# A change to a kernel

A Trainium2 kernel in Tile for eight cores. Each change is traced through the code before it is run; then its result is given, and at the end why.

## The inputs

From the reference program:

~~~python
D_MODEL = 1024
BATCH = 1
SEQ = 128
DEPTH = 2
DEC_BATCH = 1
DEC_SEQ = 512
PAST_LEN = 128
GRID_W = 64
HEAD_DIM = 64
N_HEADS = 8
N_KV_HEADS = 2
GROUP = N_HEADS // N_KV_HEADS
ATTN_W = N_HEADS * HEAD_DIM
KV_W = N_KV_HEADS * HEAD_DIM
WINDOW = 128
BLOCK = 128
HY_W = 512
FILT_EMB = 33
FILT_BANDS = (FILT_EMB - 1) // 2
FILT_HIDDEN = 64
D_FF = 2816
CONV_W = 3
ROPE_BASE = 10000.0
LN_EPS = 1e-5
DEEPNORM_ALPHA = (2 * DEPTH) ** 0.25
DEEPNORM_BETA = (8 * DEPTH) ** -0.25
IN_COLS = ATTN_W + 2 * KV_W + 3 * HY_W + 2 * D_MODEL
SPLITS = [ATTN_W, ATTN_W + KV_W, ATTN_W + 2 * KV_W, ATTN_W + 2 * KV_W + 3 * HY_W,
          ATTN_W + 2 * KV_W + 3 * HY_W + D_MODEL]
kernel_name = 'hybrid_dit_swa_hyena_deepnorm_step'
~~~

The reference program's inputs, by name, type and shape, before any split over the cores:

~~~text
x_prompt: bfloat16 [1, 128, 1024]
x_sample: bfloat16 [1, 512, 1024]
cache_k: bfloat16 [1, 2, 128, 2, 64]
cache_v: bfloat16 [1, 2, 128, 2, 64]
c: bfloat16 [1, 1024]
c_ctx: bfloat16 [1024]
w_ada: bfloat16 [2, 1024, 6144]
b_ada: bfloat16 [2, 6144]
w_in: bfloat16 [2, 1024, 4352]
attn_sink: bfloat16 [2, 8]
hy_conv_w: bfloat16 [2, 3, 1536]
hy_conv_b: bfloat16 [2, 1536]
filt_w1: bfloat16 [2, 33, 64]
filt_b1: bfloat16 [2, 64]
filt_freq1: bfloat16 [2, 64]
filt_w2: bfloat16 [2, 64, 64]
filt_b2: bfloat16 [2, 64]
filt_freq2: bfloat16 [2, 64]
filt_w3: bfloat16 [2, 64, 1024]
hy_bias: bfloat16 [2, 512]
w_pa: bfloat16 [2, 512, 1024]
w_pb: bfloat16 [2, 512, 1024]
w_out: bfloat16 [2, 1024, 1024]
ln1_g: bfloat16 [2, 1024]
ln1_b: bfloat16 [2, 1024]
w_up: bfloat16 [2, 1024, 5632]
ffn_conv_w: bfloat16 [2, 3, 2816]
ffn_conv_b: bfloat16 [2, 2816]
w_down: bfloat16 [2, 2816, 1024]
ln2_g: bfloat16 [2, 1024]
ln2_b: bfloat16 [2, 1024]
~~~

## The kernel

This version passes the check below. Parts that the changes do not touch are left out, as marked.

~~~python
import math
import numpy as np
import concourse.bass as bass
from concourse import mybir
BF = mybir.dt.bfloat16
F32 = mybir.dt.float32
I32 = mybir.dt.int32
AF = mybir.ActivationFunctionType
OP = mybir.AluOpType
AX = mybir.AxisListType
import ml_dtypes
BF_NP = ml_dtypes.bfloat16
# ... lines 13 to 35 left out
def _tables():
    t = {}
    t["ident"] = np.eye(128).astype(BF_NP)
    sel = np.zeros((4, 2, 128), np.float32)
    sel[2:4, 0] = 1.0
    sel[0, 1] = 1.0
    t["sel"] = sel.astype(BF_NP)
# ... lines 43 to 68 left out
    C, S = dft(512)
# ... lines 70 to 106 left out
UCH = [(0, 384), (384, 640)]
DCH = [(0, 383), (383, 640)]
# ... lines 109 to 113 left out
def kernel(tc, ins, outs):
# ... lines 115 to 118 left out
    mm_ = nc.tensor.matmul
    V = nc.vector
    S = nc.scalar
# ... lines 122 to 124 left out
    with es:
        P1 = es.enter_context(tc.sbuf_pool(name="p1", bufs=1))
        P2 = es.enter_context(tc.sbuf_pool(name="p2", bufs=2))
        PW = es.enter_context(tc.sbuf_pool(name="pw", bufs=1))
        PA = es.enter_context(tc.sbuf_pool(name="pa", bufs=2))
# ... lines 130 to 157 left out
        cst = {}
        def load_const(nm, shape, view, dt=BF):
            t = P1.tile(shape, dt, name="c_" + nm)
            dma(t[:], view)
            cst[nm] = t
# ... lines 163 to 174 left out
        def vrow(r, n, w0, w1, src):
            t, o = (vb1, 0) if r < 8 else (vb2, 8)
            dma(t[2 * (r - o):2 * (r - o) + 2 * n, w0:w1], src, nc.gpsimd)
# ... lines 178 to 214 left out
        def load_win_c(l, t, cols):
            src = ins["w_in"][l].rearrange("(k p) n -> p k n", p=128)
            for o, off in cols:
                dma(t[:, :, o:o + 64], src[:, :, bass.ds(off, 64)])
        def load_win_r(l, t):
            load_win_c(l, t, ((128, pid * 64 + 1280), (192, pid * 64 + 768), (0, kvh * 64 + 512), (64, pid * 64)))
        def load_win_b(l, t):
            src = ins["w_in"][l].rearrange("(k p) n -> p k n", p=128)
            dma(t[:, :, 384:512], src[:, :, bass.ds(pid * 128 + 2304, 128)])
            dma(t[:, :, 512:640], src[:, :, bass.ds(pid * 128 + 3328, 128)])
# ... lines 225 to 233 left out
        for j, nm in enumerate(("filt_b1", "filt_freq1", "filt_b2", "filt_freq2")):
# ... lines 235 to 237 left out
        V.tensor_tensor(out=cT[:, 2:4, :], in0=cF[:], in1=cT[:, 0:2, :], op=OP.subtract)
# ... lines 239 to 243 left out
        for c in (2, 8):
            V.tensor_scalar(out=vta[:, c:c + 2], in0=vta[:, c:c + 2], scalar1=1.0, scalar2=None, op0=OP.add)
        V.tensor_scalar(out=vta[:, 4:6], in0=vta[:, 4:6], scalar1=0.5, scalar2=None, op0=OP.mult)
# ... lines 247 to 265 left out
        def ada_chunk(l, s):
            ps = psum("sm")
            for k in range(8):
                mm_(ps[:, 0:2], ada_t[l, s][:, k, :], cT[:, 0:2, k], start=k == 0, stop=False)
                mm_(ps[:, 0:2], ada_t[l, s][:, k, :], cT[:, 2:4, k], start=False, stop=k == 7)
            b = vta[:, 2 * s + l:2 * s + l + 1]
            if s < 2 and l == 0:
                V.tensor_scalar(out=modv[l][:, s, :], in0=ps[:, 0:2], scalar1=b, scalar2=None, op0=OP.add)
            else:
                S.activation(modv[l][:, s, :], ps[:, 0:2], AF.Identity, scale=0.5 if s == 2 else 1.0, bias=b)
        ab = {}
        def affine(l, which_ln, lm, ssc, ssh):
# ... lines 278 to 281 left out
            for w in range(2):
                S.activation(t[:, 1, w:w + 1], modv[lm][:, ssc, w:w + 1], AF.Identity, scale=vcol(b, l), bias=modv[lm][:, ssh, w:w + 1])
# ... lines 284 to 291 left out
        def corr(l, which_ln, W, nc_, qs=(0, 1), late=None):
# ... lines 293 to 298 left out
            for q in qs:
                ps = psum("at")
                for k in range(8):
                    mm_(ps[0:40, :h], E[:, k, :], W[:, k, q * h:(q + 1) * h], start=k == 0, stop=k == 7)
# ... lines 303 to 307 left out
        def corr_mm(ps, p, key, o, c0, c1):
            sg = segs(c0, c1)
            for i, (s0, s1, w) in enumerate(sg):
                mm_(ps[0:p, s0 - c0:s1 - c0], crt[key][w][:, o:o + p], lnr["rw"][c0][:, s0 - c0:s1 - c0], start=False, stop=True, skip_group_check=True)
# ... lines 312 to 325 left out
        for c0, c1, w in segs(0, 383) + segs(383, 640):
            i = V.tensor_scalar(out=h_sb[:, c0:c1], in0=xp[:, c0:c1], scalar1=modv[0][:, 1, w:w + 1],
                                scalar2=modv[0][:, 0, w:w + 1], op0=OP.mult, op1=OP.add)
# ... lines 329 to 331 left out
        def pair(nm, ch):
            return [P1.tile([128, 8, c1 - c0], BF, name=f"{nm}{i}") for i, (c0, c1) in enumerate(ch)]
        e1 = [pair("e1a", [(0, 384), (383, 640)]), pair("e1b", DCH)]
        ex, e3, e4 = pair("e2", [(0, 384), (383, 640)]), pair("e3", UCH), pair("e4", UCH)
        e2 = [ex[0], ex[1][:, :, 0:256]]
        eu = [pair("e5", DCH), e1[0], ex]
# ... lines 338 to 341 left out
        def gather(dst, src, pattern="R p f -> S p R f", mode="repeat"):
            cc, sems = cc_box
            s = sems.pop(0)
            inc = cc.remote_dma_broadcast_einops(dst, src, remote_sem=s, **{mode: pattern})
# ... lines 346 to 371 left out
        def filt_mlp(l, a):
# ... lines 373 to 375 left out
            for h in range(2):
                if a == 0:
                    mm_(ps[h * 64:(h + 1) * 64, 0:384], w1f[:], cst["feats"][:, h * 384:(h + 1) * 384], start=True, stop=True)
                else:
                    mm_(ps[h * 64:(h + 1) * 64, 0:384], w2f[h * 64:(h + 1) * 64, :], h0[h * 64:(h + 1) * 64, :], start=True, stop=True)
            u = P2.tile([128, 384], F32, name="fu", tag="t1", bufs=3)
            V.tensor_scalar(out=u[:, :384], in0=ps[:, :384], scalar1=fq[:, 2 * a:2 * a + 1],
                            scalar2=fq[:, 2 * a + 1:2 * a + 2], op0=OP.mult, op1=OP.add)
            rn = P2.tile([128, 512], F32, name="frn", tag="t2", bufs=1)
            V.tensor_scalar(out=rn[:, :384], in0=u[:, :384], scalar1=M, scalar2=None, op0=OP.add)
            V.scalar_tensor_tensor(out=u[:, :384], in0=rn[:, :384], scalar=-M, in1=u[:, :384], op0=OP.add, op1=OP.subtract)
# ... lines 387 to 392 left out
            S.activation(h, u[:, :384], AF.Sin, scale=-2 * math.pi)
        def filt_w3(l):
# ... lines 395 to 399 left out
            for q in range(5):
                h, c = divmod(q * 128, 384)
                o = psB[:, c:c + 128] if h else psA[:, c:c + 128]
                mm_(o, h2[h * 64:(h + 1) * 64, c:c + 128], w3v[h * 64:(h + 1) * 64], start=True, stop=True)
            wv = cst["win"]
            V.tensor_tensor(out=hw[:, 0:3, :], in0=psA[:, 0:384].rearrange("p (a b) -> p a b", a=3), in1=wv[:, 0:3, :], op=OP.mult)
            V.tensor_tensor(out=hw[:, 3:5, :], in0=psB[:, 0:256].rearrange("p (a b) -> p a b", a=2), in1=wv[:, 3:5, :], op=OP.mult)
            for i in (0, 1):
                V.tensor_tensor(out=hw[0:1, i, 0:64], in0=hw[0:1, i, 0:64], in1=hyb[:, l, :], op=OP.add)
            hsd = P1.tile([128, 2, 5, 64], BF, name="fhsd", tag="fhsd")
            V.tensor_tensor(out=hsd[:, 0], in0=hw[:, :, 0:64], in1=hw[:, :, 64:128], op=OP.add)
            V.tensor_tensor(out=hsd[:, 1], in0=hw[:, :, 64:128], in1=hw[:, :, 0:64], op=OP.subtract)
            fst[l] = hsd
        def filt_dft(l):
            hsd = fst[l]
            ps = psum("mm")
            D = cst["dft"]
            for cs in range(2):
                for j in range(4):
                    o = cs * 256 + j * 64
                    for i in range(4):
                        mm_(ps[:, o:o + 64], D[:, cs, i, j * 128:(j + 1) * 128], hsd[:, cs, 1 + i, :], start=i == 0, stop=i == 3)
            g = P1.tile([128, 768], F32, name=f"GG{l}", tag="GG")
            S.copy(g[:, 0:512], ps[:])
            V.tensor_copy(g[:, 512:768], ps[:, 0:256])
            GG[l] = g
            ps = psum("mm")
            Dp = cst["dftp"]
            for cs in range(2):
                mm_(ps[:, cs * 64:cs * 64 + 64], Dp[:, cs, :], hsd[:, cs, 0, :], start=True, stop=True)
            g = P1.tile([128, 192], F32, name=f"GGp{l}", tag="GGp")
            V.tensor_copy(g[:, 0:128], ps[:, 0:128])
            V.tensor_copy(g[:, 128:192], ps[:, 0:64])
            GGp[l] = g
# ... lines 434 to 453 left out
        def load_up(l):
            t = PW.tile([128, 8, 704], BF, name="wup", tag="wup")
            src = ins["w_up"][l].rearrange("(k p) n -> p k n", p=128)
            dma(t[:, :, 0:352], src[:, :, bass.ds(pid * 352, 352)])
# ... lines 458 to 460 left out
        def load_up2(l, t):
            src = ins["w_up"][l].rearrange("(k p) n -> p k n", p=128)
            dma(t[:, :, 352:704], src[:, :, bass.ds(pid * 352 + 2816, 352)])
        def load_dn(l):
            t2 = PW.tile([128, 8, 3, 128], BF, name="wdn", tag="wdn")
            src = ins["w_down"][l].rearrange("(r q) n -> q r n", q=352)
            for i in range(3):
                p = 128 if i < 2 else 96
                dma(t2[0:p, :, i, :], src[i * 128:i * 128 + p])
# ... lines 470 to 478 left out
        def ln_stats(yf, parts, eslot):
# ... lines 480 to 482 left out
            for i, (t, sq, c0) in enumerate(tl):
                mm_(ps[:, i:i + 1], yf[:, t:t + 128], onesd[:], start=True, stop=True)
            for i, (t, sq, c0) in enumerate(tl):
                mm_(ps[:, m + i:m + i + 1], sq[:, t - c0:t - c0 + 128], onesd[:], start=True, stop=True)
# ... lines 487 to 489 left out
        lnr = {"rw": {}}
        def ln_chain(m, eslot, rows=True):
            sm = P2.tile([128, 10], F32, name="lsm", tag="lsm")
            marks["chain"] = V.tensor_reduce(out=sm[:, 0:2 * m], in_=eslot[:, :, 0:2 * m].rearrange("p r f -> p f r"), axis=AX.X, op=OP.add)
# ... lines 494 to 496 left out
            sc = P2.tile([128, 5, 4], BF, name="lsc", tag="lsc")
            V.scalar_tensor_tensor(out=sqm, in0=mu, scalar=-1.0, in1=mu, op0=OP.mult, op1=OP.mult)
            if rows:
                V.tensor_copy(sc[:, 0:m, 0], mu)
            V.tensor_tensor(out=ve, in0=sqm, in1=sm[:, m:2 * m], op=OP.add)
            V.tensor_scalar(out=ve, in0=ve, scalar1=0.0, scalar2=EPS, op0=OP.max, op1=OP.add)
            wi = P2.tile([128, 5], I32, name="lwi", tag="lwi")
            V.tensor_scalar(out=wi[:, 0:m], in0=ve.bitcast(I32), scalar1=1, scalar2=None, op0=OP.logical_shift_right)
            V.tensor_scalar(out=y0.bitcast(I32), in0=wi[:, 0:m], scalar1=-1.0, scalar2=float(0x5F3759DF), op0=OP.mult, op1=OP.add)
            V.tensor_tensor(out=q, in0=y0, in1=y0, op=OP.mult)
            V.tensor_scalar(out=ys, in0=y0, scalar1=0.375, scalar2=None, op0=OP.mult)
            V.tensor_tensor(out=w1, in0=q, in1=ve, op=OP.mult)
            V.scalar_tensor_tensor(out=q, in0=w1, scalar=-10.0 / 3.0, in1=w1, op0=OP.add, op1=OP.mult)
            V.scalar_tensor_tensor(out=r, in0=q, scalar=5.0, in1=ys, op0=OP.add, op1=OP.mult)
            if not rows:
                V.scalar_tensor_tensor(out=w[:, 5, 0:m], in0=mu, scalar=-1.0, in1=r, op0=OP.mult, op1=OP.mult)
                return w
            V.tensor_copy(sc[:, 0:m, 2], r)
            V.tensor_tensor(out=sc[:, 0:m, 1], in0=ve, in1=r, op=OP.mult)
            V.tensor_tensor(out=sc[:, 0:m, 3], in0=r, in1=sc[:, 0:m, 2], op=OP.subtract)
            return sc
        def ln_rows(sc, ranges):
            c0 = ranges[0][0]
            tl = lntiles(c0, ranges[-1][1])
            n = ranges[-1][1] - c0
            pt = psum("at", BF, 1024)
            for i, t in enumerate(tl):
                nc.tensor.transpose(pt[0:4, i * 128:(i + 1) * 128], sc[:, i, :], ident[:])
            rw = P2.tile([4, 640], BF, name="rw", tag="rw")
            m = len(tl)
            f = m if tl[-1] - c0 == (m - 1) * 128 else m - 1
            V.tensor_copy(rw[:, :f * 128], pt[0:4, :f * 128])
            if f < m:
                V.tensor_copy(rw[:, f * 128:n], pt[0:4, m * 128 - (n - f * 128):m * 128])
            return rw, c0, ranges
        def ln_rows2(t):
            rw, c0, ranges = t
            for r0, r1 in ranges:
                pr = psum("at")
                mm_(pr[:, :r1 - r0], cst["sel"][:, 0, :], rw[:, r0 - c0:r1 - c0], start=True, stop=True)
                S.copy(rbc[:, r0:r1], pr[:, :r1 - r0])
                lnr["rw"][r0] = rw[:, r0 - c0:r1 - c0]
        def ln_apply(yf, c0, c1, eng=None):
            n = c1 - c0
            pm = psum("at")
            mm_(pm[:, :n], cst["sel"][:, 1, :], lnr["rw"][c0], start=True, stop=True)
            t1 = P2.tile([128, 384], F32, name="t1", tag="t1", bufs=3)
            V.tensor_tensor(out=t1[:, :n], in0=yf[:, c0:c1], in1=pm[:, :n], op=OP.subtract)
            (eng or V).tensor_tensor(out=t1[:, :n], in0=t1[:, :n], in1=rbc[:, c0:c1], op=OP.mult)
            return t1
        rbc = P1.tile([128, 640], F32, name="rbc")
        def scale_a(yf, c0, c1, abt, hdst):
            for s0, s1, w in segs(c0, c1):
                V.tensor_scalar(out=hdst[:, s0:s1], in0=yf[:, s0:s1], scalar1=abt[:, 0, w:w + 1], scalar2=None, op0=OP.mult)
        def prompt_view(t):
            return t
        layer_w = {}
        marks = {}
        ipp = {}
        def ip_mm(l, ci, j, B):
            c0, c1 = DCH[ci]
            n = c1 - c0
            src = e1[l][ci]
            W = win_t[l]
            ps = psum("mm")
            for k in range(8):
                i = mm_(ps[:, :n], W[:, k, j * 128:(j + 1) * 128], src[:, k, 0:n], start=k == 0, stop=k == 7)
                marks.setdefault(("in", l), i)
                if j == 3:
                    marks.setdefault(("gate", l), i)
            ipp[ci, j] = ps
        def ip_ev(l, ci, j, B):
            c0, c1 = DCH[ci]
            n = c1 - c0
            ps = ipp[ci, j]
            if l:
                corr_mm(ps, 128, (0, 2), j * 128, c0, c1)
            def ev(out, p0, p1, s0, s1, eng):
                if l:
                    V.tensor_tensor(out=out, in0=ps[p0:p1, s0 - c0:s1 - c0], in1=rbc[p0:p1, s0:s1], op=OP.mult)
                elif eng == 0:
                    S.copy(out, ps[p0:p1, s0 - c0:s1 - c0])
                else:
                    V.tensor_copy(out, ps[p0:p1, s0 - c0:s1 - c0])
            if j == 0:
                ev(B["kq"][:, c0:c1], 0, 128, c0, c1, 0)
                for s0, s1, w in segs(c0, c1):
                    if w == 1:
                        S.copy(B["q"][:, s0:s1], B["kq"][64:128, s0:s1])
                        continue
                    ns = s1 - s0
                    cos = cst["cos"][:, s0 - 128:s1 - 128]
                    if l:
                        cr = P2.tile([128, 260], F32, name="cr", tag="cr", bufs=1)
                        nc.gpsimd.tensor_tensor(out=cr[:, :ns], in0=cos, in1=rbc[:, s0:s1], op=OP.mult)
                        cos = cr[:, :ns]
                    pr = psum("at")
                    mm_(pr[:, :ns], cst["rot"][:], B["kq"][:, s0:s1], start=True, stop=True)
                    ta = P2.tile([128, 384], F32, name="ra", tag="t1", bufs=3)
                    V.tensor_tensor(out=ta[:, :ns], in0=ps[:, s0 - c0:s1 - c0], in1=cos, op=OP.mult)
                    tb = P2.tile([128, 512], F32, name="rb", tag="t2", bufs=1)
                    V.tensor_tensor(out=tb[:, :ns], in0=pr[:, :ns], in1=cst["sin"][:, s0 - 128:s1 - 128], op=OP.mult)
                    V.tensor_tensor(out=B["k"][:, s0:s1], in0=ta[0:64, :ns], in1=tb[0:64, :ns], op=OP.add)
                    nc.gpsimd.tensor_tensor(out=B["q"][:, s0:s1], in0=ta[64:128, :ns], in1=tb[64:128, :ns], op=OP.add)
            elif j == 1:
                for s0, s1, w in segs(c0, c1):
                    ev(zb1[:, zc(s0):zc(s1 - 1) + 1], 0, 128, s0, s1, 0)
            elif j == 2:
                for s0, s1, w in segs(c0, c1):
                    ev(zb2[:, zc(s0):zc(s1 - 1) + 1], 0, 64, s0, s1, 1)
                if l:
                    t = P2.tile([128, 384], F32, name="uvt", tag="t1", bufs=3)
                    S.copy(t[64:128, :n], ps[64:128, :n])
                    nc.gpsimd.tensor_tensor(out=B["uv"][64:128, c0:c1], in0=t[64:128, :n], in1=rbc[64:128, c0:c1], op=OP.mult)
                else:
                    ev(B["uv"][64:128, c0:c1], 64, 128, c0, c1, 0)
            else:
                src = ps[:, :n]
                if l:
                    t = P2.tile([128, 384], F32, name="gt", tag="t1", bufs=3)
# ... lines 617 to 623 stand in the diff
        cwt = [None, None]
        def conv_diags(l):
            t = P1.tile([128, 9, 128], BF, name="cw", tag="cw")
            for r in range(3):
                nc.gpsimd.tensor_scalar(out=t[:, r, :], in0=ident[:], scalar1=vcol(r, l), scalar2=None, op0=OP.mult)
                nc.gpsimd.tensor_scalar(out=t[0:64, 3 + r, 0:64], in0=ident[0:64, 0:64], scalar1=vcol(4 + r, l, 0, 64), scalar2=None, op0=OP.mult)
            cwt[l] = t
        def ffn_diags(l):
            t = P1.tile([128, 9, 128], BF, name="fcw", tag="cw")
            for i in range(3):
                p = 128 if i < 2 else 96
                for r in range(3):
                    nc.gpsimd.tensor_scalar(out=t[0:p, 3 * i + r, 0:p], in0=ident[0:p, 0:p], scalar1=vcol(8 + 3 * i + r, l, 0, p), scalar2=None, op0=OP.mult)
            cwt[l] = t
        def table(func):
            S.activation(dmy[:], onesdf[:], func)
        def conv(l, B, c0, c1):
            n = c1 - c0
            t = cwt[l]
            p1 = psum("mm")
            p2 = psum("mm")
            for s0, s1, w in segs(c0, c1):
                a = zc(s0)
                m = s1 - s0
                for r in range(3):
                    mm_(p1[:, s0 - c0:s1 - c0], t[:, r, :], zb1[:, a + r - 1:a + r - 1 + m], start=r == 0, stop=r == 2)
                for r in range(3):
                    mm_(p2[0:64, s0 - c0:s1 - c0], t[0:64, 3 + r, 0:64], zb2[:, a + r - 1:a + r - 1 + m], start=r == 0, stop=r == 2)
            S.activation(B["xx"][:, c0:c1], p1[:, :n], AF.Identity, bias=vcol(3, l))
            V.scalar_tensor_tensor(out=B["uv"][0:64, c0:c1], in0=p2[0:64, :n], scalar=vcol(7, l, 0, 64), in1=B["xx"][0:64, c0:c1],
                                   op0=OP.add, op1=OP.mult)
        def uv_trans(l, B, b0, b1):
            tp = psum("at", BF, 1024)
            m = b1 - b0
            for i in range(m):
                nc.tensor.transpose(tp[:, i * 128:(i + 1) * 128], B["uv"][:, (b0 + i) * 128:(b0 + i + 1) * 128], ident[:])
            V.tensor_copy(B["uvT"][:, b0:b1, :], tp[:, 0:m * 128].rearrange("p (a b) -> p a b", b=128))
        hst = {}
        def hy_dft(l, B, sample):
# ... lines 663 to 665 left out
            for cs in range(2):
                for j in range(nf):
                    o = cs * wd + j * 64
                    for i in range(nf):
                        lhs = cst["dft"][:, cs, i, j * 128:(j + 1) * 128] if sample else cst["dftp"][:, cs, :]
                        mm_(ps[:, o:o + 64], lhs, B["uvT"][:, (1 if sample else 0) + i, 0:64], start=i == 0, stop=i == nf - 1)
            hst[sample] = ps
        def hy_prod(l, B, sample):
# ... lines 674 to 681 left out
            (nc.gpsimd if sample else V).tensor_tensor(out=yf[:, 0, :wd], in0=p1[:, :wd], in1=p1[:, wd:2 * wd], op=OP.add)
# ... lines 683 to 685 left out
        def hy_idft_mm(l, B, sample):
# ... lines 687 to 690 left out
            for cs in range(2):
                for j in range(nf):
                    rhs = cst["idft"][:, cs, j, :] if sample else cst["dftp"][:, 2 + cs, :]
                    mm_(py[64:128, :n], yf[:, cs, j * 64:(j + 1) * 64], rhs, start=(cs == 0 and j == 0), stop=(cs == 1 and j == nf - 1))
# ... lines 695 to 699 left out
        def att_scores(l, B, bs):
            ckT, cv = layer_w[l]["ctx"]
            st = []
            for b in bs:
                ps = psum("mm")
                if b < 0:
                    nk = 1
                    mm_(ps[:, 0:128], B["q"][:, 0:128], B["kq"][0:64, 0:128], start=True, stop=True)
                    vs = [B["uvT"][:, 0, 64:128]]
                else:
# ... lines 710 to 712 left out
                    first = True
                    if b > 0:
                        mm_(ps[:, 128:256], ident[:], cst["mask"][:, 0:128], start=True, stop=False, skip_group_check=True)
                        first = False
                    if b < 3:
                        mm_(ps[:, (nk - 1) * 128:nk * 128], ident[:], cst["mask"][:, 128:256], start=first, stop=False, skip_group_check=True)
                    mm_(ps[:, 0:128], q, ckT[:], start=False, stop=False, skip_group_check=True)
                    mm_(ps[:, 128:nk * 128], q, B["k"][:, 128 + lo * 128:128 + hi * 128], start=False, stop=True, skip_group_check=True)
# ... lines 721 to 723 left out
        def att_soft(l, st):
            nb = len(st)
            sm = P2.tile([128, 6, 4], F32, name="asm", tag="asm", bufs=4)
            for i, (b, ps, w, vs, _) in enumerate(st):
                V.tensor_reduce(out=sm[:, 0, i:i + 1], in_=ps[:, :w], axis=AX.X, op=OP.max)
                V.tensor_scalar(out=sm[:, 1, i:i + 1], in0=sm[:, 0, i:i + 1], scalar1=-0.125, scalar2=sinkf[:, l:l + 1], op0=OP.mult, op1=OP.min)
            for i, (b, ps, w, vs, _) in enumerate(st):
# ... lines 731 to 735 left out
                S.activation(e[:, :w], ps[:, :w], AF.Exp, scale=0.125, bias=sm[:, 1, i:i + 1], accum_out=sm[:, 2, i:i + 1])
# ... lines 737 to 739 left out
        def att_norm(st, sm):
            nb = len(st)
            V.tensor_tensor(out=sm[:, 4, 0:nb], in0=sm[:, 2, 0:nb], in1=sm[:, 3, 0:nb], op=OP.add)
# ... lines 743 to 747 left out
        def att_pt(st, D, both=False):
            pts = []
            for i, (b, ps, w, vs, e) in enumerate(st):
                pt = psum("at")
                for t in range(w // 128):
                    mm_(pt[:, t * 128:(t + 1) * 128], e[:, t * 128:(t + 1) * 128], D[:, i, :], start=True, stop=True)
# ... lines 754 to 757 left out
                    V.tensor_copy(p[:, :w], pt[:, :w])
                pts.append(p)
            return pts
        def att_po(l, B, st, pts):
            po = psum("at")
            for i, (b, ps, w, vs, e) in enumerate(st):
                nk = w // 128
                for t in range(nk):
                    x = mm_(po[0:64, i * 128:(i + 1) * 128], vs[t], pts[i][:, t * 128:(t + 1) * 128], start=t == 0, stop=t == nk - 1)
            o = 128 + st[0][0] * 128
            V.tensor_copy(B["ah"][0:64, o:o + len(st) * 128], po[0:64, 0:len(st) * 128])
        def kv_prep(l, B):
            tp = psum("sm", BF, 1024)
            nc.tensor.transpose(tp[:, 0:64], B["kq"][0:64, 0:128], ident[0:64, 0:64])
            kvt = P2.tile([128, 128], BF, name="kvt", tag="kvt")
            V.tensor_copy(kvt[:, 0:64], tp[:, 0:64])
            V.tensor_copy(kvt[:, 64:128], B["uvT"][:, 0, 64:128])
            B["kvt"] = kvt
        def kv_out(l, B):
            gather(ekv[:], B["kvt"][:])
            for r in (0, 4):
                nc.sync.dma_start(out=outs[2][0, l, :, r // 4, :], in_=ekv[:, r, 0:64])
                nc.sync.dma_start(out=outs[3][0, l, :, r // 4, :], in_=ekv[:, r, 64:128])
        def proj(l, B, ci):
            c0, c1 = UCH[ci]
            n = c1 - c0
            wpab, wout = layer_w[l]["pab"]
            pa = psum("mm")
            pb = psum("mm")
            for r in range(8):
                i_ = mm_(pa[:, :n], wpab[0:64, r, :], e2[ci][0:64, r, :], start=r == 0, stop=r == 7)
                marks["proj", l, ci] = i_
                marks.setdefault(f"proj{l}", i_)
                mm_(pb[:, :n], wpab[64:128, r, :], e2[ci][64:128, r, :], start=r == 0, stop=r == 7)
            return pa, pb
        def proj_ev(l, B, ci, pa, pb):
            c0, c1 = UCH[ci]
# ... lines 795 to 802 stand in the diff
        def out_prep(l, B):
            ag = P1.tile([128, 2], F32, name=f"ag{l}")
            V.tensor_tensor(out=ag[:], in0=ab[l, 1][:, 0, :], in1=modv[l][:, 2, :], op=OP.mult)
            t = P1.tile([128, 384], F32, name="axa", tag="axa")
            for s0, s1, w in segs(0, 384):
                S.mul(t[:, s0:s1], B["ax"][:, s0:s1], ab[l, 1][:, 0, w:w + 1])
            axq[l] = ag, t
        def out_mm(l, B, ci):
            c0, c1 = UCH[ci]
            n = c1 - c0
            wpab, wout = layer_w[l]["pab"]
            po = psum("mm")
            for r in range(8):
                mm_(po[:, :n], wout[:, r, :], e3[ci][:, r, :], start=r == 0, stop=r == 7)
            if ci == 0:
                ag, t = axq[l]
                for s0, s1, w in segs(c0, c1):
                    V.scalar_tensor_tensor(out=B["h2"][:, s0:s1], in0=po[:, s0:s1], scalar=ag[:, w:w + 1],
                                           in1=t[:, s0:s1], op0=OP.mult, op1=OP.add)
                gather(e4[ci][:], B["h2"][:, c0:c1])
            for s0, s1, w in segs(c0, c1):
                V.scalar_tensor_tensor(out=B["ax"][:, s0:s1], in0=po[:, s0 - c0:s1 - c0], scalar=modv[l][:, 2, w:w + 1],
                                       in1=B["ax"][:, s0:s1], op0=OP.mult, op1=OP.add)
            return ln_sq(B["ax"], c0, c1, B["yb"], ci == 1), c0, c1
        def out_send(l, B, ci):
            c0, c1 = UCH[ci]
            scale_a(B["ax"], c0, c1, ab[l, 1], B["h2"])
            gather(e4[ci][:], B["h2"][:, c0:c1])
        def out_fin(l, B, ci):
            c0, c1 = UCH[ci]
            finq[ci] = ln_apply(B["ax"], c0, c1, nc.gpsimd)
        def out_fin2(l, B, ci):
            c0, c1 = UCH[ci]
            S.activation(B["ax2"][:, c0:c1], finq[ci][:, :c1 - c0], AF.Identity, scale=agb[:, 0 + l:1 + l], bias=agb[:, 2 + l:3 + l])
        finq = {}
        upp = {}
        def up_mm(l, B, ci, i, which=(0, 1)):
            c0, c1 = UCH[ci]
# ... lines 841 to 843 left out
            for w in which:
                ps = psum("mm")
                for k in range(8):
                    x = mm_(ps[0:p, :n], wup[:, k, w * 352 + i * 128:w * 352 + i * 128 + p], e4[ci][:, k, :], start=k == 0, stop=k == 7)
                    marks.setdefault(("up", l), x)
                upp[ci, i, w] = ps
        cvs = {}
        def up_e1(l, B, ci, i):
            c0, c1 = UCH[ci]
            d0, d1 = DCH[ci]
# ... lines 854 to 864 left out
        def up_e2(l, B, ci, i):
            d0, d1 = DCH[ci]
# ... lines 867 to 869 left out
            for s0, s1, w in segs(d0, d1):
                a = zc(s0)
                m = s1 - s0
                for r in range(3):
                    mm_(pc[0:p, s0 - d0:s1 - d0], t[0:p, 3 * i + r, 0:p], zg[i][0:p, a + r - 1:a + r - 1 + m], start=r == 0, stop=r == 2)
# ... lines 875 to 877 left out
        def up_e3(l, B, ci, i):
            d0, d1 = DCH[ci]
# ... lines 880 to 883 left out
        def down(l, B, ci, tiles):
            c0, c1 = DCH[ci]
# ... lines 886 to 890 left out
            for i in tiles:
                p = 128 if i < 2 else 96
                for r in range(8):
                    mm_(ps[:, :n], wdn[0:p, r, i, :], eu[i][ci][0:p, r, 0:n], start=(i == 0 and r == 0), stop=(i == 2 and r == 7))
        def post_mm(l, B, ci):
            c0, c1 = DCH[ci]
            ps = dnp[ci]
            for s0, s1, w in segs(c0, c1):
                V.scalar_tensor_tensor(out=B["ax2"][:, s0:s1], in0=ps[:, s0 - c0:s1 - c0], scalar=modv[l][:, 5, w:w + 1],
                                       in1=B["ax2"][:, s0:s1], op0=OP.mult, op1=OP.add)
# ... lines 901 to 905 left out
        def post_hn(l, B, ci):
            c0, c1 = DCH[ci]
            scale_a(B["ax2"], c0, c1, ab[l, 2], B["hn"])
            gather(e1[1][ci][:], B["hn"][:, c0:c1])
# ... lines 910 to 912 left out
        def post_fin(l, B, ci):
            c0, c1 = DCH[ci]
            finq[ci] = ln_apply(B["ax2"], c0, c1)
        def post_fin2(l, B, ci):
            c0, c1 = DCH[ci]
            n = c1 - c0
            t1 = finq[ci]
            S.activation(B["axn"][:, c0:c1], t1[:, :n], AF.Identity, scale=agb[:, 4 + l:5 + l], bias=agb[:, 6 + l:7 + l])
# ... lines 921 to 932 left out
        def fin_mm(B, ci):
            c0, c1 = DCH[ci]
            ps = dnp[ci]
            for s0, s1, w in segs(c0, c1):
                V.scalar_tensor_tensor(out=fin["yb"][:, s0:s1], in0=ps[:, s0 - c0:s1 - c0], scalar=modv[1][:, 5, w:w + 1],
                                       in1=B["ax2"][:, s0:s1], op0=OP.mult, op1=OP.add)
            S.activation(fin["sq"][:, c0:c1], fin["yb"][:, c0:c1], AF.Square)
            m = len(FT[ci])
            tp = psum("mm", BF, 1024)
            for i, q in enumerate(FT[ci]):
                nc.tensor.transpose(tp[:, i * 128:(i + 1) * 128], fin["yb"][:, q * 128:(q + 1) * 128], ident[:])
            ot = P2.tile([128, 4, 128], BF, name="ot", tag="ot", bufs=1)
            V.tensor_copy(ot[:, 0:m, :], tp[:, :m * 128].rearrange("p (a b) -> p a b", b=128))
            fin["ot"] = ot
        def fin_send(ci):
            gather(fin["eo"][ci], fin["ot"][:, 0:len(FT[ci]), :], "R p i d -> S p i R d")
        def fin_stats(ci):
            m = len(FT[ci])
            ps = psum("at")
            for i, q in enumerate(FT[ci]):
                mm_(ps[:, i:i + 1], fin["yb"][:, q * 128:(q + 1) * 128], onesd[:], start=True, stop=True)
                mm_(ps[:, m + i:m + i + 1], fin["sq"][:, q * 128:(q + 1) * 128], onesd[:], start=True, stop=True)
            st = P2.tile([128, 10], F32, name="st", tag="st")
            S.copy(st[:, 0:2 * m], ps[:, 0:2 * m])
            gather(est[1][ci][:, :, 0:2 * m], st[:, 0:2 * m])
        def fin_apply(ci, sc, i, aff, eng):
            t = fin["t"]
            q = FT[ci][i]
            o = fin["o"][:, q, :]
            y = fin["eo"][ci][:, i].rearrange("p r d -> p (r d)")
            if aff is S:
                S.activation(o, y, AF.Identity, scale=sc[:, 4, i:i + 1], bias=sc[:, 5, i:i + 1])
            else:
                V.tensor_scalar(out=o, in0=y, scalar1=sc[:, 4, i:i + 1], scalar2=sc[:, 5, i:i + 1], op0=OP.mult, op1=OP.add)
            eng.tensor_tensor(out=o, in0=o, in1=t[:, 0, :], op=OP.mult)
            eng.tensor_tensor(out=o, in0=o, in1=t[:, 1, :], op=OP.add)
        def fin_out(q):
            dst = outs[0][0] if q == 0 else outs[1][0, (q - 1) * 128:q * 128, :]
            nc.sync.dma_start(out=dst, in_=fin["o"][:, q, :])
        def bufs_for(l, ax_t):
            B = {}
            B["kq"] = P1.tile([128, 640], BF, name="kq", tag="kq")
            B["q"] = P1.tile([64, 640], BF, name="q", tag="q")
            B["k"] = P1.tile([64, 640], BF, name="k", tag="k")
# ... lines 977 to 983 stand in the diff
            B["h2"] = P2.tile([128, 640], BF, name="h2", tag="h")
            B["hn"] = P2.tile([128, 640], BF, name="hn", tag="h")
            B["u2"] = P1.tile([128, 3, 640], BF, name="u2", tag="u2")
            B["val"] = [P1.tile([128, 640], BF, name=f"val{i}", tag=f"val{i}") for i in range(3)]
            B["yb"] = P1.tile([128, 640], BF, name="yb", tag="uv")
            B["yb2"] = P1.tile([128, 640], BF, name="yb2", tag="xx")
            B["ax"] = ax_t
            B["ax2"] = P2.tile([128, 640], F32, name="ax2", tag="ax")
            if l == 0:
                B["axn"] = P2.tile([128, 640], F32, name="axn", tag="ax")
            return B
        def warm(n):
            ps = psum("at")
            for i in range(n):
                mm_(ps[:], ident[:], cst["dft"][:, 0, 0, :], start=True, stop=True)
        def front3(l, B, h, sp, gl=((0, 3), (0, 4), (1, 3), (1, 4))):
            gi = list(gl)
            gate = []
            def g_mm():
                a = gi.pop(0)
                ip_mm(l, a[0], a[1], B)
                gate.append(a)
            def g_ev():
                while gate:
                    a = gate.pop(0)
                    ip_ev(l, a[0], a[1], B)
            hy_dft(l, B, False)
            hy_dft(l, B, True)
            mp = att_soft(l, sp)
            s01 = att_scores(l, B, [0, 1])
            m01 = att_soft(l, s01)
            s23 = att_scores(l, B, [2, 3])
            dp = att_norm(sp, mp)
            pp = att_pt(sp, dp)
            hy_prod(l, B, False)
            g_mm()
            d01 = att_norm(s01, m01)
            p01 = att_pt(s01, d01, True)
            hy_prod(l, B, True)
            g_ev()
            m23 = att_soft(l, s23)
            att_po(l, B, sp, pp)
            att_po(l, B, s01, p01)
            hy_idft_mm(l, B, False)
            hy_idft_mm(l, B, True)
            h["c"]()
            hy_out(l, B, 0, 128)
            hy_out(l, B, 128, 384)
            gather(e2[0][:], B["ah"][:, 0:384])
            hy_out(l, B, 384, 640)
            d23 = att_norm(s23, m23)
            p23 = att_pt(s23, d23)
            g_mm()
# ... lines 1037 to 1043 stand in the diff
                g_mm()
                g_ev()
            return rest
        def back(l, B, h):
            run = lambda k: h[k]() if k in h else None
            kv_prep(l, B)
            pj = proj(l, B, 0)
            h["g"]()
            proj_ev(l, B, 0, *pj)
# ... lines 1053 to 1058 stand in the diff
            q0 = out_mm(l, B, 0)
            q1 = out_mm(l, B, 1)
            warm(3)
            ln_stats(B["yb"], [q0, q1], est[0][0])
            out_send(l, B, 1)
            run("a")
            warm(5 if l else 2)
            sc = ln_chain(5, est[0][0])
            table(AF.Gelu)
            up_mm(l, B, 0, 0)
            run("c")
            rw = ln_rows(sc, UCH)
            up_mm(l, B, 0, 1, (0,))
            ln_rows2(rw)
            run("k")
            up_mm(l, B, 0, 1, (1,))
            up_e1(l, B, 0, 0)
            up_mm(l, B, 0, 2, (0,))
            up_e1(l, B, 0, 1)
            up_e2(l, B, 0, 0)
            up_mm(l, B, 0, 2, (1,))
            up_e2(l, B, 0, 1)
            up_e1(l, B, 0, 2)
            up_e3(l, B, 0, 0)
            up_mm(l, B, 1, 0)
            up_e2(l, B, 0, 2)
            run("m")
            up_e3(l, B, 0, 1)
            up_e1(l, B, 1, 0)
            up_mm(l, B, 1, 1)
            up_e3(l, B, 0, 2)
            up_e2(l, B, 1, 0)
            up_e1(l, B, 1, 1)
            up_e3(l, B, 1, 0)
            out_fin(l, B, 0)
            out_fin(l, B, 1)
            up_mm(l, B, 1, 2)
# ... lines 1096 to 1118 left out
        with tc.collective(replica_groups=ALL, sems=24,
                           shared_outs=[t[:] for t in e1[0] + e1[1] + ex + e3 + e4 + eu[0] + [ekv]] + [t[:] for a in est for t in a] + [t[:] for t in eab.values()]) as cc:
            cc_box[0] = cc
            cc_box[1] = list(cc.sems)
            gather(e1[0][0][:, :, 0:383], h_sb[:, 0:383])
# ... lines 1124 to 1140 left out
            load_const("sel", [4, 2, 128], tabs["sel"][:, :, :])
# ... lines 1142 to 1150 left out
            B0 = bufs_for(0, ax)
            conv_diags(0)
            gather(e1[0][1][:], h_sb[:, 383:640])
# ... lines 1154 to 1156 left out
            ip(0, 0, 2, B0)
            ip(0, 0, 1, B0)
            filt_mlp(0, 1)
            ip(0, 1, 2, B0)
            filt_mlp(1, 1)
            ip(0, 1, 1, B0)
            conv(0, B0, 0, 382)
            conv(0, B0, 382, 640)
            filt_w3(0)
            table(AF.Exp)
            ip_mm(0, 0, 0, B0)
            ip_mm(0, 1, 0, B0)
            uv_trans(0, B0, 0, 5)
            layer_w[0] = {"ctx": ctx_fin(0, ctx0), "pab": pab0, "up": up0}
            ip_ev(0, 0, 0, B0)
            ip_ev(0, 1, 0, B0)
            sp0 = att_scores(0, B0, [-1])
            filt_dft(0)
            def f0c():
                vec_b()
                ada_chunk(0, 3)
                ada_chunk(0, 4)
                ada_chunk(0, 2)
            def f0c2():
                affine(0, 1, 0, 4, 3)
            def f0p():
                loads_after(marks["proj0"])
                load_up2(0, up0)
                filt_w3(1)
            r0 = front3(0, B0, {"c": f0c, "c2": f0c2}, sp0)
            def f0k():
                loads_after(marks["up", 0])
                load_ada(0, 5)
                load_ada(1, 1)
                layer_w[0]["dn"] = load_dn(0)
                load_ada(1, 0)
                win_t[1] = load_win_a(1)
                load_win_r(1, win_t[1])
                load_win_b(1, win_t[1])
                box.append(load_ctx(1))
                load_ada(1, 3)
                load_ada(1, 4)
            def f0a():
                ada_chunk(0, 5)
            def f0m():
                ada_chunk(1, 1)
                ada_chunk(1, 0)
                affine(0, 2, 1, 1, 0)
            def f0l():
                conv_diags(1)
            box = []
            back(0, B0, {"g": r0, "p": f0p, "k": f0a, "m": f0m, "c": f0k, "d": f0l, "a": lambda: filt_dft(1)})
            ctx1 = box[0]
            B1 = bufs_for(1, B0["axn"])
            post_mm(0, B0, 1)
            corr(0, 2, win_t[1], 640, (0,))
            post_st(0, B0)
            post_hn(0, B0, 1)
            late = []
            corr(0, 2, win_t[1], 640, (1,), late)
            sc = ln_chain(5, est[1][0])
            ip_mm(1, 0, 2, B1)
            rw = ln_rows(sc, DCH)
            for o, i_ in late:
                V.tensor_copy(o, i_)
            ip_mm(1, 0, 1, B1)
            ln_rows2(rw)
            loads_after(marks["chain"])
            layer_w[1] = {}
            layer_w[1]["pab"] = load_pab(1)
            load_ada(1, 2)
            layer_w[1]["up"] = load_up(1)
            layer_w[1]["dn"] = load_dn(1)
            ip_ev(1, 0, 2, B1)
            ip_ev(1, 0, 1, B1)
            ip_mm(1, 0, 0, B1)
            ip_mm(1, 1, 2, B1)
            ip_ev(1, 0, 0, B1)
            ip_mm(1, 1, 1, B1)
            conv(1, B1, 0, 382)
            ip_ev(1, 1, 2, B1)
            ip_ev(1, 1, 1, B1)
            ip_mm(1, 1, 0, B1)
            uv_trans(1, B1, 0, 2)
            layer_w[1]["ctx"] = ctx_fin(1, ctx1)
            conv(1, B1, 382, 640)
            ip_ev(1, 1, 0, B1)
            uv_trans(1, B1, 2, 5)
            sp1 = att_scores(1, B1, [-1])
            def f1c():
                ada_chunk(1, 3)
                ada_chunk(1, 4)
                ada_chunk(1, 2)
            def f1c2():
                affine(1, 1, 1, 4, 3)
            def f1p():
                post_fin(0, B0, 0)
                post_fin(0, B0, 1)
            def f1e():
                post_fin2(0, B0, 0)
                post_fin2(0, B0, 1)
            def f1k():
                ada_chunk(1, 5)
            def f1l():
                loads_after(marks["up", 1])
                load_ada(1, 5)
                fin_load()
        with tc.collective(replica_groups=ALL, sems=24,
                           shared_outs=[t[:] for t in e1[0] + ex + e3 + e4 + eu[0] + [ekv]] + [t[:] for a in est for t in a] + [eab[1, 1][:]]) as cc:
            cc_box[0] = cc
            cc_box[1] = list(cc.sems)
            r1 = front3(1, B1, {"c": f1c, "c2": f1c2}, sp1)
            back(1, B1, {"g": r1, "p": f1p, "e": f1e, "c": f1l, "k": f1k})
            fin_mm(B1, 1)
            fin_stats(1)
            fin_send(1)
            scA = ln_chain(2, est[1][0], rows=False)
            scB = ln_chain(3, est[1][1], rows=False)
            fin_apply(0, scA, 1, S, nc.gpsimd)
            fin_apply(0, scA, 0, S, V)
            fin_apply(1, scB, 0, V, V)
            fin_apply(1, scB, 1, S, V)
            fin_apply(1, scB, 2, S, V)
            for q in (0, 2, 3, 1, 4):
                fin_out(q)
~~~

## The check

Each version is built for the chip and then run in the instruction-level simulator with its race detector on. The run must end, and the outputs must be finite and agree with the reference within bounds. A version can fail by a data race, a semaphore race, a deadlock, NaN or inf, wrong values, a read of memory that it has not written, or a refusal by the build. The simulator fills memory that was never written with NaN and refuses most reads of bytes that still belong to an earlier tile. Tile gives a tile its slot at its first write; tiles of one tag take their slots in the order in which the code first writes them, while other ready work may be reordered; a deadlock over slots is found when the kernel is built.

## Change 1, to the kernel above

~~~diff
--- before.py
+++ after.py
@@ -617,7 +617,7 @@
                     S.copy(t[:, :n], src)
                     src = t[:, :n]
                     nc.gpsimd.tensor_tensor(out=src, in0=src, in1=rbc[:, c0:c1], op=OP.mult)
-                S.activation(B["g"][:, j - 3, c0:c1], src, AF.Tanh, scale=0.5)
+                S.activation(B["g"][ci][:, j - 3, 0:n], src, AF.Tanh, scale=0.5)
         def ip(l, ci, j, B):
             ip_mm(l, ci, j, B)
             ip_ev(l, ci, j, B)
@@ -795,8 +795,10 @@
             n = c1 - c0
             ta = P2.tile([128, 384], F32, name="ma", tag="t1", bufs=3)
             tb = P2.tile([128, 512], F32, name="mb", tag="t2", bufs=1)
-            V.scalar_tensor_tensor(out=ta[:, :n], in0=B["g"][:, 0, c0:c1], scalar=1.0, in1=pa[:, :n], op0=OP.add, op1=OP.mult)
-            V.scalar_tensor_tensor(out=tb[:, :n], in0=B["g"][:, 1, c0:c1], scalar=1.0, in1=pb[:, :n], op0=OP.add, op1=OP.mult)
+            g = B["g"][ci]
+            o = 0 if ci == 0 else 1
+            V.scalar_tensor_tensor(out=ta[:, :n], in0=g[:, 0, o:o + n], scalar=1.0, in1=pa[:, :n], op0=OP.add, op1=OP.mult)
+            V.scalar_tensor_tensor(out=tb[:, :n], in0=g[:, 1, o:o + n], scalar=1.0, in1=pb[:, :n], op0=OP.add, op1=OP.mult)
             V.tensor_tensor(out=B["mg"][:, c0:c1], in0=ta[:, :n], in1=tb[:, :n], op=OP.add)
             gather(e3[ci][:], B["mg"][:, c0:c1])
         axq = {}
@@ -977,7 +979,7 @@
             B["uv"] = P1.tile([128, 640], BF, name="uv", tag="uv")
             B["uvT"] = P1.tile([128, 5, 128], BF, name="uvT", tag="uvT")
             B["xx"] = P1.tile([128, 640], BF, name="xx", tag="xx")
-            B["g"] = P1.tile([128, 2, 640], BF, name="g", tag="g")
+            B["g"] = [P1.tile([128, 2, c1 - c0], BF, name=f"g{i}", tag=f"g{i}") for i, (c0, c1) in enumerate([(0, 384), (383, 640)])]
             B["ah"] = P1.tile([128, 640], BF, name="ah", tag="ah")
             B["mg"] = P1.tile([128, 640], BF, name="mg", tag="kq")
             B["fo"] = P1.tile([128, 640], BF, name="fo", tag="kq")
@@ -1037,7 +1039,6 @@
             att_po(l, B, s23, p23)
             gather(e2[1], B["ah"][:, 384:640])
             h["c2"]()
-            ffn_diags(l)
             def rest():
                 g_ev()
                 g_mm()
@@ -1053,6 +1054,7 @@
             pj = proj(l, B, 1)
             proj_ev(l, B, 1, *pj)
             run("p")
+            ffn_diags(l)
             corr(l, 1, layer_w[l]["up"], 704)
             run("e")
             out_prep(l, B)
~~~

### Trace

1. The hunks in order.
 - `ip_ev`, gate branch: the Tanh output moves from `B["g"][:, j - 3, c0:c1]` to `B["g"][ci][:, j - 3, 0:n]`.
 - `proj_ev`: both gate reads move to `g = B["g"][ci]`, columns `o:o + n`, with `o` 0 for `ci == 0` and 1 otherwise.
 - `bufs_for`: one [128, 2, 640] bf16 tile under tag `g` becomes two tiles, tags `g0` and `g1`, in the bufs=1 pool P1.
 - `front3`: `ffn_diags(l)` is taken out after `h["c2"]()`.
 - `back`: `ffn_diags(l)` is put in after `run("p")`, before `corr`.
 No PSUM bank, semaphore or gather changes.

2. Shapes and space. The ranges `(0, 384)` and `(383, 640)` give widths 384 and 257. The old tile took 2*640*2 = 2560 bytes per partition; the new ones take 1536 and 1028, 2564 together before padding. Growth is negligible even after padding, so no space sum is needed.

3. Gate writes. `ip_ev` sets `c0, c1 = DCH[ci]` with `DCH = [(0, 383), (383, 640)]`.
 - ci=0, j=3: n = 383, so plane 0 of `g0` gets columns 0..382.
 - ci=0, j=4: plane 1 of `g0` gets columns 0..382.
 - ci=1, j=3 and j=4: n = 257, so `g1` gets columns 0..256, which are tokens 383..639.
 The default `gl` in `front3` lists exactly these four pairs, and neither printed `front3` call overrides it. Is each write in bounds? 383 <= 384 and 257 <= 257. It is, and the ScalarE Tanh takes the same PSUM or SBUF source as before.

4. Gate reads for ci=1. `proj_ev` uses `UCH = [(0, 384), (384, 640)]`, so n = 256 and o = 1: columns 1..256 of `g1`, tokens 384..639. Column 1 is token 384, as `pa[:, :n]` requires, and the last column 256 was written in step 3. This half is aligned and fully covered.

5. Gate reads for ci=0. Here n = 384 and o = 0, so `in0=g[:, 0, o:o + n]` reads columns 0..383 of `g0`. Who writes column 383? Step 3 gives 0..382 only. Before the change, token 383 lived in column 383 of the single tile, written by the ci=1 evaluation at `c0:c1` = 383:640. That value now lands in column 0 of `g1`, which no read touches: `g1` is read from column 1. The same hole exists in plane 1 through `g[:, 1, o:o + n]`.

6. Could another line fill column 383 of `g0`? `B["g"]` is now a Python list, so an unchanged left-out line with the old tuple indexing of `B["g"]` could not work. The printed text holds no memset of it. The extra width resembles `e1a`'s 384 columns, but the gather there fills `[:, :, 0:383]` and `ip_mm` consumes `0:n` with n = 383, so that pattern does not supply a 384th gate value. Tag `g0` is first used by layer 0, and nothing printed fills those bytes. The hole stays open.

7. Consequence. In layer 0, `back` runs `pj = proj(l, B, 0)`, then `h["g"]()`, then `proj_ev(l, B, 0, *pj)`. The read of column 383 produces `ta` column 383 on all partitions, then `B["mg"]` column 383, then `gather(e3[ci][:], ...)` and `out_mm`. The unwritten bytes are consumed as data, so the failure belongs to the read itself. Any NaN downstream is its result.

8. Moved `ffn_diags`. Tile tag `cw` has one slot: `conv_diags(0)`, `ffn_diags(0)`, `conv_diags(1)`, `ffn_diags(1)`. Does the move reorder first writes? `conv` of the layer is finished in program order before `front3`. The first printed consumer of the FFN diagonals is `mm_(pc[0:p, ...], t[0:p, 3 * i + r, 0:p], ...)` in `up_e2`, after `out_mm` and `up_e1`. `run("d")`, which calls `conv_diags(1)`, stands in left-out lines; `filt_w3` and `post_fin` under `run("p")` use no `cw` tile. `ffn_diags` still precedes `up_e2`, so the tag order holds. The work is GpSimd over SBUF only, which the Trainium skill's GPSIMD page allows, PSUM being the barred memory.

9. Weighing. The split tiles are correct in ci=1 and in bounds everywhere, and the moved diagonals keep their order. The remaining fault is column 383 of `g0`, read in both planes in layer 0 with no writer on any schedule. The forecast is a failure by a read of memory never written, with NaN as its visible form should the simulator let it flow on.

Verdict before the run: it reads memory that it has not written, or goes out of bounds (chance of passing: 3 in 100).

### Result

The version read memory that it had not written, or went out of bounds.

~~~text
concourse.bass_interp.WorkerFailure: Worker process crashed during simulation: 1 (exit code 1), 2 (exit code 1), 3 (exit code 1), 4 (exit code 1), 6 (exit code 1), 7 (exit code 1), 8 (exit code 1)
Worker 1 raised RuntimeError: Attempt to read data for sbuf tensor g0_381 (id: 99) accessed memory that's partially uninitialized
(The other workers' errors are in this exception's `raised`, and on stderr.)
~~~

## Trying a fix

Step 5 found it: the message's `g0_381` is a `g0` tile, whose column 383 no line writes in either plane. The repair puts token 383's gate there. `ip_ev` with `ci == 1` holds it in `src` column 0, for both j values.

~~~diff
--- before.py
+++ after.py
@@ -619,4 +619,6 @@
                     nc.gpsimd.tensor_tensor(out=src, in0=src, in1=rbc[:, c0:c1], op=OP.mult)
                 S.activation(B["g"][ci][:, j - 3, 0:n], src, AF.Tanh, scale=0.5)
+                if ci == 1:
+                    S.activation(B["g"][0][:, j - 3, 383:384], src[:, 0:1], AF.Tanh, scale=0.5)
         def ip(l, ci, j, B):
             ip_mm(l, ci, j, B)
~~~

Both planes of `g0` become full: `h["g"]()` runs the last two gate evaluations before `proj_ev(l, B, 0, *pj)`, so the new writes come first in program order and Tile orders the reads. The value is the Tanh that the single tile held. No tile, bank or semaphore is added. The remaining risk is a fault hidden behind this one, in the moved `ffn_diags` or left-out lines; the trace found none. Chance of passing: 91 in 100.

The patched version passed the check.

The pass confirms that the missing gate column was the failing version's one fault that the check meets. The moved `ffn_diags` passed with it, but no run tested that hunk alone. The patch cures the fault (not run on a chip). It gives up part of the split: `proj_ev` for ci=0 again depends on both ci=1 gate evaluations, and ScalarE gains two one-column instructions per layer. Writing column 383 of `g0` is not the only possible repair: `proj_ev` for ci=0 could instead take token 383's gate from column 0 of `g1` in a separate read (not run).

## Why change 1 failed

The rule, from the message, is that every byte that a VectorE read like this one covers must have been written. The gates are written by `DCH` and read by `UCH`. The single tile hid that difference, because both chunks wrote it at their own token columns and together left no gap.

A chip would be harmed too (not run): by the code, token 383 would be gated by leftover SBUF bytes.

The trace in hindsight. Step 5 decided it, on the writes counted in step 3. The message settles step 6's doubt whether an unseen line filled the column. Step 8 rested partly on left-out lines for `run("d")` and for which tile `up_e2` uses; the crash in `g0` did not settle that, while the patched version passed with the move in place, which bears step 8 out as far as the simulator goes.

To carry over. When a shared buffer is split into per-chunk tiles, compare the chunk bounds of the writer with those of the reader: an element that moves across a boundary between two chunk lists must still be written in the tile from which it is read.
